# A change to a kernel

A Trainium2 kernel in raw Bass. Each change is traced through the code before it is run; then its result is given, and at the end why.

## The inputs

From the reference program:

~~~python
D_MODEL = 1024
BATCH = 1
SEQ = 256
DEPTH = 1
GRID_W = 64
CTX_LEN = 256
N_MIXERS = 2
MIXER_GDN = 0
MIXER_POOL = 1
N_DIRS = 2
GDN_HEADS = 8
GDN_HEAD_DIM = 128
GDN_KEY_DIM = GDN_HEADS * GDN_HEAD_DIM
GDN_VALUE_DIM = GDN_HEADS * GDN_HEAD_DIM
GDN_QKV_DIM = 2 * GDN_KEY_DIM + GDN_VALUE_DIM
GDN_AB_DIM = N_DIRS * 2 * GDN_HEADS
GDN_PROJ_DIM = GDN_QKV_DIM + GDN_VALUE_DIM + GDN_AB_DIM
CONV_W = 5
CHUNK = 64
POOL_WINDOWS = (2, 4, 8, 16)
POOL_GROUPS = len(POOL_WINDOWS)
POOL_GROUP_DIM = D_MODEL // POOL_GROUPS
N_EXPERTS = 16
EC_CAPACITY_FACTOR = 2
D_EXPERT = 2048
N_MOD = 6
RMS_EPS = 1e-6
DEPTH_2 = 2
Q_BLOCK = 128
D_RNN = 1024
N_RNN_BLOCKS = 8
RNN_BLOCK = D_RNN // N_RNN_BLOCKS
CONV_WIDTH = 4
LRU_C = 8.0
N_HEADS = 16
HEAD_DIM = 64
D_ATTN = N_HEADS * HEAD_DIM
D_FF = 2816
EPS = 1e-6
N_BRANCH = 2
OFF_LRU_X = 0
OFF_LRU_G = OFF_LRU_X + D_RNN
OFF_Q = OFF_LRU_G + D_RNN
OFF_K = OFF_Q + D_ATTN
OFF_V = OFF_K + D_ATTN
OFF_F = OFF_V + D_ATTN
def setup_inputs(seed=0):
    out = dict(first_inputs(seed))
    for name, value in second_inputs(seed + 1).items():
        if name != "x":
            out[name + "_2"] = value
    return out
def setup_inputs(seed=0):
    import zlib
    import numpy as np
    out = dict(_drawn_inputs(seed))
    spreads = {}
    factors = {'ctx': 4.091,
     'c_ctx': 8.0,
     'b_mod': 2.801,
     'norm_mix_g': 8.0,
     'norm_ffn_g': 8.0,
     'gdn_o_gain': 8.0,
     'g_ffn1_2': 4.462,
     'g_mix_2': 4.825,
     'b_gate_2': 8.0,
     'conv_b_2': 2.822,
     'b_a_2': 26.841,
     'b_x_2': 8.0,
     'g_q_2': 8.0,
     'g_k_2': 8.0,
     'g_ffn2_2': 5.088}
    for name, (base, spread) in spreads.items():
        noise = np.random.default_rng([zlib.crc32(name.encode()), seed]).standard_normal(out[name].shape)
        drawn = base * np.exp(spread * noise) if base else spread * noise
        out[name] = __import__('jax').numpy.asarray(drawn.astype(out[name].dtype))
    for name, factor in factors.items():
        out[name] = (out[name] * factor).astype(out[name].dtype)
    return out
~~~

## The kernel

This version passes the check below. Parts that the changes do not touch are left out, as marked.

~~~python
import math
from contextlib import ExitStack
import concourse.bass as bass
from concourse import mybir
ALU = mybir.AluOpType
ACT = mybir.ActivationFunctionType
F32 = mybir.dt.float32
AX_X = mybir.AxisListType.X
P = 128
D = 1024
KC = D // P
T = 256
NT = T // P
EPS = 1e-6
HEADS = 8
# ... lines 16 to 31 left out
C_TIE = 3
C_IOTA = 5
C_BD = 6
C_CAUSAL = 7
N_SHARED = 9
# ... lines 37 to 43 stand in the diff
        self.sem = {n: ctx.enter_context(nc.semaphore(f"{stage}_{n}")) for n in per_turn}
        self.made = {n: 0 for n in per_turn}
    def next(self, name):
        self.made[name] += 1
        return self.sem[name]
# ... lines 49 to 53 left out
def retire(nc, one, two, others):
    with nc.Block() as block:
        @block.sync
        def _(sp):
            for s in [*one.sem.values(), *two.sem.values(), *others]:
                sp.sem_clear(s)
class Turns:
    def __init__(self, nc, ctx, stage, per_turn):
        self.per = per_turn
        self.sem = {n: ctx.enter_context(nc.semaphore(f"{stage}_{n}")) for n in per_turn}
        self.made = {n: 0 for n in per_turn}
    def next(self, name):
        self.made[name] += 1
        return self.sem[name]
    def at(self, turn, name, count=None):
        return self.per[name] * turn + (self.per[name] if count is None else count)
# ... lines 70 to 72 left out
def first_block_mixer(nc, env):
    a = env.inputs
    with ExitStack() as ctx:
        def sb(name, shape):
            return ctx.enter_context(nc.sbuf_tensor(name, shape, F32))
        const = env.const
        ident = const[:, C_ID, :]
        ones = const[:, C_ONES, :]
        ring = env.ring
        ps = env.ps
        hT = env.hT
# ... lines 84 to 89 stand in the diff
        coef = sb("mix_coef", [P, 2, KC])
        cact = sb("c_act", [P, KC, 32])
        wab = sb("w_ab", [P, KC, 32])
        alog = sb("a_log_rows", [P, 16])
# ... lines 94 to 111 left out
        A = sb("A_blocks", [P, 2, 16, P])
        xrow = A[:].rearrange("p a u c -> p (a u c)").rearrange("p (n d) -> p n d", n=4)
# ... lines 114 to 121 left out
        space = ring[:, 0:2, :].rearrange("p s n -> p (s n)")
        oT = space[:, 0:2048].rearrange("p (h t) -> p h t", h=HEADS)
        S, W, vs, vn = (space[:, 2048 + 512 * n:2560 + 512 * n].rearrange("p (x c) -> p x c", x=4) for n in range(4))
        Y = space[:, 4096:6144].rearrange("p (u c) -> p u c", u=16)
# ... lines 126 to 142 stand in the diff
        s_mod = ctx.enter_context(nc.semaphore("w_mod_late_loaded"))
        s_w = [ctx.enter_context(nc.semaphore(f"w_head_{n}_loaded")) for n in "qkvz"]
        s_wo = [ctx.enter_context(nc.semaphore(f"w_out_{n}_loaded")) for n in range(2)]
# ... lines 146 to 151 stand in the diff
        pre = Turns(nc, ctx, "mix_pre", {
            "zeroed": 2, "vecT_ps": 1, "vecT": 1, "c_act": 1, "xT_ps": 4, "xT": 4, "xsum": 4, "mean": 1, "std": 1, "rstd": 1, "xn": 4,
            "xnT_ps": 8, "mod_rows": 1, "modT_ps": 1, "modT": 1, "coef": 1, "uT_d": 4, "uT_a": 4,
            "ab_ps": 1, "ab": 1, "abT_ps": 1, "gate_in": 1, "gabs": 1, "gneg": 1, "alog": 1, "glog": 1, "softp": 1, "beta": 1, "grate": 1,
            "gcum_ps": 1, "gcum": 1, "gtail": 1, "gexps": 1})
        hd = Turns(nc, ctx, "head", {
            "k_ps": 1, "qz_ps": 1, "v_ps": 1, "ktap": 1, "qtap": 1, "vtap": 1, "kconv": 1, "qconv": 1, "vconv": 1, "taps": 9,
            "ksilu": 1, "qsilu": 1, "vsilu": 1, "zsilu": 1, "sq": 2, "Tk_ps": 1, "ktok": 1, "ss_ps": 1, "mod_ps": 1, "mod_row": 1,
# ... lines 160 to 166 stand in the diff
        stage = ctx.enter_context(ExitStack())
        block = stage.enter_context(nc.Block())
        PAIRS = HEADS // 2
        CHAINS = [(hh, d) for hh in range(2) for d in range(2)]
# ... lines 171 to 177 left out
        def _(sp):
            for n in (2, 3, 0, 1):
                src = a["ctx"] if n < 2 else a["x"]
                sp.dma_start(xrow[:, n, :], src[0, (n % 2) * P:(n % 2 + 1) * P, :]).then_inc(s_x, 16)
            sp.dma_start(const[:], a["const"][:, 0:N_SHARED, :]).then_inc(s_vec, 16)
# ... lines 183 to 185 left out
            for name, n in rows:
                v = a[name]
                v = v if len(v.shape) == 1 else v.rearrange("a b -> (a b)")
                sp.dma_start(vrow[at:at + n, 0, :], v.rearrange("(n p) -> n p", p=P)).then_inc(s_vec, 16)
                at += n
            assert at == NV1
            sp.dma_start(vrow[0:120, 1, :], a["gdn_conv_w"][0].rearrange("w (n p) -> (w n) p", p=P)).then_inc(s_vec, 16)
# ... lines 193 to 195 left out
            def head_weights(h):
                for j in (1, 0, 3, 2):
# ... lines 198 to 200 left out
                    sp.dma_start(wh[:, :, j, :], w_in[:, :, j * D + h * P:j * D + (h + 1) * P]).then_inc(s_w[j], 16)
            def mod_slab(h):
# ... lines 203 to 205 left out
                sp.dma_start(ring[:, 4, :].rearrange("p (k n) -> p k n", k=KC), w_mod[:, :, n * 512:(n + 1) * 512]).then_inc(s_mod, 16)
            def blocks_in(p):
                sp.wait_ge(hd.sem["A"], hd.at(2 * p + 1, "A"))
                for b in range(4):
# ... lines 210 to 231 stand in the diff
                    sp.dma_start(masks[:], a["const"][:, N_SHARED:, :]).then_inc(s_ab, 16)
                    sp.dma_start(wab[:], w_in[:, :, 4096:4128]).then_inc(s_ab, 16)
                    sp.dma_start(alog[:], a["gdn_a_log"].rearrange("o d h -> o (d h)").to_broadcast((P, 16))).then_inc(s_ab, 16)
                    sp.dma_start(dtb[:], a["gdn_dt_bias"].rearrange("o d h -> o (d h)").to_broadcast((P, 16))).then_inc(s_ab, 16)
            head_weights(0)
            mod_slab(0)
# ... lines 238 to 243 stand in the diff
                    blocks_out((h - 3) // 2)
            sp.wait_ge(hd.sem["v_ps"], HEADS)
            sp.dma_start(ring[:, NR - 1, :].rearrange("p (k n) -> p k n", k=KC), w_out[:, :, 0:512]).then_inc(s_wo[0], 16)
            blocks_in(PAIRS - 1)
            sp.wait_ge(hd.sem["mod_ps"], HEADS)
            env.moe_prefetch(sp, 4, 5)
            blocks_out(PAIRS - 1)
            sp.dma_start(ring[:, 3, :].rearrange("p (k n) -> p k n", k=KC), w_out[:, :, 512:1024]).then_inc(s_wo[1], 16)
            sp.wait_ge(pr.sem["oT"], pr.at(PAIRS - 1, "oT"))
            env.moe_prefetch(sp, 1, 3)
            sp.wait_ge(s_h1, KC // 2)
            env.moe_prefetch(sp, NR - 1, NR)
            sp.wait_ge(s_h1, KC)
            env.moe_prefetch(sp, 0, 1)
            env.moe_prefetch(sp, 3, 4)
        @block.tensor
        def _(pe):
            def got(name, h, n=None):
                pe.wait_ge(hd.sem[name], hd.at(h, name, n))
            def gotp(name, p, n=None):
                pe.wait_ge(pr.sem[name], pr.at(p, name, n))
# ... lines 265 to 272 left out
            pe.wait_ge(s_vec, 16 * 9)
            nc.tensor.transpose(ps[7][:, 0:NV1], vrow[0:NV1, 0, :], const[0:NV1, C_ID, 0:NV1])
            nc.tensor.transpose(ps[7][:, 128:248], vrow[0:120, 1, :], const[0:120, C_ID, 0:120]).then_inc(pre.next("vecT_ps"), 1)
            pe.wait_ge(s_x, 16 * 4)
# ... lines 277 to 302 left out
            def project(out, j, tok0, start=True):
                for k in range(KC):
                    i = nc.tensor.matmul(out, wh[:, k, j, :], uT[:, k, tok0:2 * T], start=(start and k == 0), stop=(k == KC - 1),
                                         skip_group_check=True)
                return i
            def k_projected(h):
                pe.wait_ge(s_w[1], 16 * (h + 1))
# ... lines 310 to 314 left out
            def qz_projected(h):
                pe.wait_ge(s_w[0], 16 * (h + 1))
                pe.wait_ge(s_w[3], 16 * (h + 1))
# ... lines 318 to 328 left out
            def v_projected(h):
                pe.wait_ge(s_w[2], 16 * (h + 1))
# ... lines 331 to 351 left out
            def mod_late(h):
                pe.wait_ge(s_mod, 16 * (h + 1))
# ... lines 354 to 381 left out
            def tail(h):
                v_tokens(h)
                decay_rows(h)
                products(h)
            def head(h, before_tail=None):
                k_projected(h)
                if before_tail is not None:
                    tail(before_tail)
# ... lines 390 to 393 left out
                mod_late(h)
            def rows32(b):
                return slice(32 * b, 32 * b + 32)
            def cols32(b):
# ... lines 398 to 406 stand in the diff
                        for n, (d, src, dst) in enumerate(((0, 1, 0), (0, 3, 2), (1, 0, 1), (1, 2, 3))):
                            u = unit(d, hh, t)
# ... lines 409 to 422 stand in the diff
                        for d, b in ((0, 0), (0, 2), (1, 1), (1, 3)):
                            u = unit(d, hh, t)
                            nc.tensor.matmul(ps[2][rows32(b), at], X[rows32(b), u, cols32(b % 2)], G32[rows32(b), hh * 4 + t, :],
                                             start=True, stop=True, skip_group_check=True)
                        for d, b, dst in ((0, 0, 1), (1, 3, 2)):
                            u = unit(d, hh, t)
                            i = nc.tensor.matmul(ps[1][rows32(dst), at], G32[rows32(b), hh * 4 + t, :], X[rows32(b), u, cols32(b % 2)],
                                                 start=True, stop=True, skip_group_check=True)
# ... lines 431 to 433 left out
                lo, hi = slice(0, 64), slice(64, 128)
# ... lines 435 to 448 left out
            def scan(p):
                hb, par = last_head(p), p % 2
# ... lines 451 to 455 left out
                for c in range(4):
# ... lines 457 to 466 left out
                    for x, (hh, d) in enumerate(CHAINS):
# ... lines 468 to 470 left out
                        nc.tensor.matmul(ps[4 + x][:, 0:P], Y[:, unit(d, hh, t), :], W[:, x, :] if c else bv[:, par, hh, d, t, :],
                                         start=True, stop=True, skip_group_check=True).then_inc(pr.next("vn_ps"), 1)
                    for x, (hh, d) in enumerate(CHAINS):
# ... lines 474 to 478 left out
                        if c < 3:
                            nc.tensor.matmul(ps[4 + x][:, 0:P], ktok[:, par, hh, t, :], vs[:, x, :], start=True, stop=True, skip_group_check=True).then_inc(pr.next("S_ps"), 1)
# ... lines 481 to 494 left out
            pe.wait_ge(s_ab, 16 * 4)
# ... lines 496 to 509 left out
            nc.tensor.matmul(ps[4][:, 64:128], ones, grate[:].rearrange("p d t h -> p (d t h)"), start=False, stop=True, skip_group_check=True).then_inc(pre.next("gcum_ps"), 1)
# ... lines 511 to 530 left out
            pe.wait_ge(pr.sem["oT"], pr.at(PAIRS - 1, "oT"))
            pe.wait_ge(s_wo[0], 16)
            for m in range(KC):
                if m == 4:
                    pe.wait_ge(s_wo[1], 16)
# ... lines 536 to 539 left out
                i.then_inc(s_h1, 1)
        @block.scalar
        def _(act):
            def got(name, h, n=None):
                act.wait_ge(hd.sem[name], hd.at(h, name, n))
            def gotp(name, p, n=None):
                act.wait_ge(pr.sem[name], pr.at(p, name, n))
            act.wait_ge(s_x, 16 * 4)
# ... lines 548 to 553 left out
            act.wait_ge(pre.sem["zeroed"], 1)
            nc.scalar.activation(cact[:, :, 0:2].rearrange("p k c -> p c k"), vec[:, 0:16].rearrange("p (c k) -> p c k", c=2), ACT.Silu).then_inc(pre.next("c_act"), 1)
            act.wait_ge(env.slab_free, EARLY_MOD)
            nc.scalar.activation(ktok[:, 0, 0].rearrange("p t c -> p (t c)"), ps[4][:, :], ACT.Copy).then_inc(pre.next("mod_rows"), 1)
# ... lines 558 to 564 left out
            def tap(h, name, dst, bank, j, n):
                got(name + "_ps" if name != "q" else "qz_ps", h)
                w = 96 + 2 * 24 + j * 8 + h
                nc.scalar.activation(dst, ps[bank][:, 0:n], ACT.Copy, scale=vec[:, w:w + 1]).then_inc(hd.next(name + "tap"), 1)
            def k_begun(h):
                tap(h, "k", kT[:, h // 2 % 2, h % 2, :], 0, 1, 2 * T)
            def head(h, gates=None):
                par, hh = h // 2 % 2, h % 2
# ... lines 573 to 582 left out
                nc.scalar.activation(zs[:, par, hh].rearrange("p t c -> p (t c)"), ps[2][:, T:], ACT.Silu).then_inc(hd.next("zsilu"), 1)
# ... lines 584 to 593 left out
                nc.scalar.activation(ktok[:, par, hh].rearrange("p t c -> p (t c)"), ps[3][:, :], ACT.Copy).then_inc(hd.next("ktok"), 1)
                got("vconv", h)
# ... lines 596 to 599 left out
                nc.scalar.activation(mrow[:], ps[7][:, P:2 * P], ACT.Copy).then_inc(hd.next("mod_row"), 1)
                got("ss_ps", h)
                nc.scalar.activation(length[:, par, hh, :], ps[7][:, 0:6], ACT.Sqrt, bias=env.eps[:, 0:1]).then_inc(hd.next("length"), 1)
            def decays(h):
                for d in range(2):
                    got("arg", h, d + 1)
                    nc.scalar.activation(dec[:, d], dec[:, d], ACT.Exp, scale=-1.0).then_inc(hd.next("dec"), 1)
                got("argT", h)
# ... lines 608 to 613 stand in the diff
                nc.scalar.activation(X[64:96, 8:16, 32:64], ps[1][64:96, 0:256].rearrange("p (u c) -> p u c", u=8), ACT.Copy).then_inc(pr.next("XY32_a"), 1)
                gotp("Y64_ps", p)
                nc.scalar.activation(Y[0:64, 0:8, 64:128], ps[2][0:64, :].rearrange("p (u c) -> p u c", u=8), ACT.Copy).then_inc(pr.next("Y64_a"), 1)
                if p < PAIRS - 1:
                    decays(hb)
                for c in range(4):
                    for x, (hh, d) in enumerate(CHAINS):
                        t = tile_of(d, c)
                        gotp("vn_ps", p, 4 * c + x + 1)
                        if c < 3:
                            nc.scalar.activation(vs[:, x, :], ps[4 + x][:, 0:P], ACT.Copy, scale=gtail[:, 2 * p + hh, d, t:t + 1]).then_inc(pr.next("vs"), 1)
                        if c >= 2:
                            nc.scalar.activation(vn[:, x, :], ps[4 + x][:, 0:P], ACT.Copy).then_inc(pr.next("vn"), 1)
# ... lines 627 to 637 left out
            def outputs(p):
                for hh in range(2):
                    gotp("ogT_ps", p, hh + 1)
                    nc.scalar.activation(oT[:, 2 * p + hh, :], ps[(3, 1)[hh]][:, 0:T], ACT.Copy, scale=vec[:, 88:89]).then_inc(pr.next("oT"), 1)
# ... lines 642 to 651 left out
            nc.scalar.activation(ktok[:, 1, 0, 0, :], ps[5][:, 0:P], ACT.Copy).then_inc(pre.next("ab"), 1)
            act.wait_ge(s_ab, 16 * 4)
# ... lines 654 to 677 left out
        def _(dve):
            def got(name, h, n=None):
                dve.wait_ge(hd.sem[name], hd.at(h, name, n))
            def gotp(name, p, n=None):
                dve.wait_ge(pr.sem[name], pr.at(p, name, n))
# ... lines 683 to 687 left out
            nc.vector.tensor_scalar(stat[:, 2, :], stat[:, 0, :], 1.0 / D, EPS, ALU.mult, ALU.add).then_inc(pre.next("mean"), 1)
# ... lines 689 to 712 left out
            def conv(h, name, raw, bank, j, s):
# ... lines 714 to 716 left out
                for m, tap in enumerate((0, 1, 3, 4)):
                    off = tap - 2
                    lo, hi = max(0, -off), T - max(0, off)
# ... lines 720 to 731 left out
            def unit_cols(h):
                got("length", h)
                par, hh = h // 2 % 2, h % 2
# ... lines 735 to 738 left out
                nc.vector.reciprocal(inv[:, par, hh, :], length[:, par, hh, :]).then_inc(hd.next("cself"), 1)
                got("cself", h, 1)
                nc.vector.tensor_tensor(inv2[:, par, hh, :], inv[:, par, hh, :], inv[:, par, hh, :], ALU.mult).then_inc(hd.next("cself"), 1)
                nc.vector.tensor_tensor(dt(col[:, par, hh, 2, :]), beta[:, h], over_d(inv[:, par, hh, 0:4]), ALU.mult)
                got("cself", h, 2)
                nc.vector.tensor_tensor(dt(col[:, par, hh, 0, :]), beta[:, h], over_d(inv2[:, par, hh, 0:4]), ALU.mult).then_inc(hd.next("cself"), 1)
                got("cself", h, 3)
                nc.vector.tensor_tensor(dt(col[:, par, hh, 1, :]), dt(col[:, par, hh, 0, :]), gexp[:, h], ALU.mult).then_inc(hd.next("cols"), 1)
            def v_rows(h):
                par, hh = h // 2 % 2, h % 2
# ... lines 749 to 763 left out
            def blocks(h):
                par, hh = h // 2 % 2, h % 2
                got("kk_ps", h)
                for d in range(2):
                    got("dec", h, d + 1)
                    for t in range(4):
                        i = nc.vector.scalar_tensor_tensor(A[:, par, unit(d, hh, t), :], ps[3][:, t * P:(t + 1) * P], col[:, par, hh, 0, 4 * d + t:4 * d + t + 1], dec[:, d, t, :], ALU.mult, ALU.mult)
                i.then_inc(hd.next("A"), 1)
                got("kq_ps", h)
                got("decT", h)
                for d in range(2):
                    i = nc.vector.tensor_tensor(att[:, par, hh, d], ps[4][:, 0:T].rearrange("p (t c) -> p t c", t=2), decT[:, d], ALU.mult)
                i.then_inc(hd.next("att"), 1)
                for c in range(2):
                    i = nc.vector.tensor_tensor(modT[:, c, 16 + 4 * h:20 + 4 * h], ps[4][:, T:T + P].rearrange("p (q r) -> p r q", q=4)[:, c, :], vec[:, 32 + 4 * h:36 + 4 * h], ALU.add)
# ... lines 779 to 789 stand in the diff
                nc.vector.tensor_copy(X[32:64, 0:8, 0:32], ps[1][32:64, 0:256].rearrange("p (u c) -> p u c", u=8)).then_inc(pr.next("XY32_d"), 1)
                gotp("G64_ps", p)
                nc.vector.tensor_scalar(G64, ps[0][:, :].rearrange("p (u c) -> p u c", u=8), -1.0, None, ALU.mult).then_inc(pr.next("G64"), 1)
                if p < PAIRS - 1:
                    decay_args(hb)
                gotp("Y64_ps", p)
                nc.vector.tensor_copy(Y[64:128, 8:16, 0:64], ps[2][64:128, :].rearrange("p (u c) -> p u c", u=8)).then_inc(pr.next("Y64_d"), 1)
                if p < PAIRS - 1:
                    blocks(hb)
                for c in range(4):
                    if c > 0:
                        for x, (hh, d) in enumerate(CHAINS):
                            t = tile_of(d, c)
                            gotp("kS_ps", p, 4 * (c - 1) + x + 1)
                            nc.vector.scalar_tensor_tensor(W[:, x, :], ps[4 + x][:, 0:P], col[:, par, hh, 1, 4 * d + t:4 * d + t + 1], bv[:, par, hh, d, t, :], ALU.mult, ALU.subtract).then_inc(pr.next("W"), 1)
# ... lines 805 to 810 left out
                            nc.vector.tensor_copy(S[:, x, :], ps[4 + x][:, 0:P]).then_inc(pr.next("S"), 1)
                        else:
                            nc.vector.scalar_tensor_tensor(S[:, x, :], S[:, x, :], gtexp[:, 2 * p + hh, d, t:t + 1], ps[4 + x][:, 0:P], ALU.mult, ALU.subtract).then_inc(pr.next("S"), 1)
# ... lines 814 to 825 left out
                nc.vector.scalar_tensor_tensor(ostat[:, 1, :].rearrange("p (h t) -> p h t", h=2), ostat[:, 0, :].rearrange("p (h t) -> p h t", h=2), 1.0 / P, inv2[:, par, :, 4:6], ALU.mult, ALU.mult).then_inc(pr.next("omean"), 1)
# ... lines 827 to 829 left out
                nc.vector.scalar_tensor_tensor(ostat[:, 3, :].rearrange("p (h t) -> p h t", h=2), ostat[:, 2, :].rearrange("p (h t) -> p h t", h=2), float(P) ** -0.5, inv[:, par, :, 4:6], ALU.mult, ALU.mult).then_inc(pr.next("orec"), 1)
# ... lines 831 to 836 left out
            dve.wait_ge(s_ab, 16 * 4)
# ... lines 838 to 847 left out
            nc.vector.scalar_tensor_tensor(gl[:], gy[:], 0.0, gl[:], ALU.max, ALU.add).then_inc(pre.next("softp"), 1)
# ... lines 849 to 885 left out
            for m in range(KC):
                dve.wait_ge(s_h1, m // 2 * 2 + 2)
                i = nc.vector.scalar_tensor_tensor(hT[:, m, :], ps[4 + m // 2][:, (m % 2) * T:(m % 2 + 1) * T], modT[:, 0, 16 + m:17 + m], hT[:, m, :], ALU.mult, ALU.add)
            i.then_inc(env.stage_done, 1)
            dve.wait_ge(env.stage_done, 1)
        @block.gpsimd
        def _(pool):
            nc.gpsimd.memset(cact[:], 0.0).then_inc(pre.next("zeroed"), 1)
            pool.wait_ge(env.slab_free, 2)
# ... lines 895 to 918 stand in the diff
                pool.wait_ge(pr.sem["f_low"], pr.at(p, "f_low"))
                nc.gpsimd.tensor_copy(RT, R.rearrange("p i j -> p j i")).then_inc(pr.next("inverses"), 1)
        pre.close(1)
# ... lines 922 to 928 stand in the diff
def slabs_through(kind, j):
    return EARLY_MOD + GATE_UP_DOWN.index((kind, j)) + 1
def expert_slab(env, e, i):
    kind, j = GATE_UP_DOWN[i]
    w = env.inputs[{"g": "moe_w_gate", "u": "moe_w_up", "d": "moe_w_down"}[kind]][0]
    w = w[bass.ds(e, 1)].rearrange("o (k p) n -> p (o k) n", p=P)
    return w[:, j * 4:j * 4 + 4, :] if kind == "d" else w[:, j * 2:j * 2 + 2, :]
# ... lines 936 to 938 left out
def first_block_moe(nc, env):
    a = env.inputs
    with ExitStack() as ctx:
        def sb(name, shape):
            return ctx.enter_context(nc.sbuf_tensor(name, shape, F32))
        const, ring, ps, hT, modT, vec = env.const, env.ring, env.ps, env.hT, env.modT, env.vec
        ident = const[:, C_ID, :]
        ones = const[:, C_ONES, :]
        S = EXPERTS * CAP
# ... lines 948 to 969 left out
        s_wr = ctx.enter_context(nc.semaphore("w_router_loaded"))
        pre = Signals(nc, ctx, "moe_pre", {n: 0 for n in (
            "m_sq", "m_sum_ps", "m_root", "m_self", "m_uT", "logit_ps", "m_max", "m_exp", "m_aff", "utok_ps", "utok_out",
            "rank_rows_ps", "ranks", "picked", "xs_ps", "xs_out", "m_h2", "f_sq", "f_sum_ps", "f_root")})
# ... lines 974 to 1066 left out
        def _(act):
# ... lines 1068 to 1075 left out
            for n in range(4):
                act.wait_ge(pre.sem["utok_ps"], n + 1)
                nc.scalar.activation(utok[:, n // 2, (n % 2) * 512:(n % 2 + 1) * 512], ps[2 + n][:, :], ACT.Copy).then_inc(pre.next("utok_out"), 1)
            with act.Fori(0, EXPERTS) as e:
                act.wait_ge(ex.sem["gpT_ps"], ex.value(e, "gpT_ps", 1))
                nc.scalar.activation(gpT[:], ps[3][:, 256:512], ACT.Copy).then_inc(ex.next("gpT"), 1)
# ... lines 1082 to 1084 left out
                nc.scalar.activation(hidT[:].rearrange("p c s -> p (c s)"), ps[2][:, :], ACT.Copy).then_inc(ex.next("hidT"), 1)
# ... lines 1086 to 1091 left out
        def _(dve):
# ... lines 1093 to 1136 left out
            def choose(e, first):
                xcopy = nc.vector.tensor_copy(xe[:], xsT[:, :, bass.ds(e * CAP, CAP)] if not first else xsT[:, :, 0:CAP])
                for t in range(NT):
                    src = gpick[:, t, bass.ds(e, 1), :] if not first else gpick[:, t, 0:1, :]
# ... lines 1141 to 1191 left out
V_FFN, V_MIX, V_BG, V_CW, V_CB, V_BA, V_BX, V_LAM, V_GQ, V_GK, V_BF, NVL = (0, 96), 8, 16, 32, 64, 72, 80, 88, 104, 105, 106, 107
def layer_slab(env, layer, i):
    name, how, at, n = LAYER_PLAN[i]
# ... lines 1195 to 1203 left out
def second_block(nc, env, out):
    a = env.inputs
    with ExitStack() as ctx:
        def sb(name, shape):
            return ctx.enter_context(nc.sbuf_tensor(name, shape, F32))
        const, ring, ps, hT = env.const, env.ring, env.ps, env.hT
# ... lines 1210 to 1230 left out
        oT = qn
# ... lines 1232 to 1239 left out
        pre = Signals(nc, ctx, "out", {"rows_zero": 0, "lvecs_ps": 0, "lvecs": 0, "outT_ps": 0, "out_rows": 0})
# ... lines 1241 to 1290 left out
        def _(pe):
# ... lines 1292 to 1295 left out
            with pe.Fori(0, LAYERS) as l:
# ... lines 1297 to 1454 left out
                for t in range(NT):
                    i = nc.tensor.matmul(ps[6][:, t * AH:(t + 1) * AH], fg[:, 1, t * P:(t + 1) * P], ident[0:AH, 0:AH], start=(t == 0), stop=True,
                                         skip_group_check=True)
# ... lines 1458 to 1517 left out
        def bank_of_run(l, name, b, first_slab, before=0):
# ... lines 1519 to 1526 left out
        def _(act):
            with act.Fori(0, LAYERS) as l:
# ... lines 1529 to 1570 left out
                for n, (f, s, b) in enumerate(((ACT.Abs, 1.0, 0.0), (ACT.Exp, -1.0, 0.0), (ACT.Ln, 1.0, 1.0))):
                    src = fg[:, 0, :] if n == 0 else fg[:, 1, :]
# ... lines 1573 to 1599 left out
                def rx_out(which):
                    dst, bias, name, dn, s = ((r, V_BA, "ra_ps", "r", S_WA), (ig, V_BX, "ix_ps", "i", S_WX))[which]
# ... lines 1602 to 1670 left out
        def _(dve):
# ... lines 1672 to 1675 left out
            with dve.Fori(0, LAYERS) as l:
# ... lines 1677 to 1744 left out
                for b in range(8):
                    dve.wait_ge(ly.sem["qk_root"], ly.value(l, "qk_root", b + 1))
                    link(nc.vector.reciprocal(rnb[:], rnb[:]))
                    dst, g = (qn, V_GQ) if b < 4 else (kn, V_GK)
                    raw = qn[:, 2 * b:2 * b + 2, :] if b < 2 else two(ps[b % 4][:, :])
                    nc.vector.scalar_tensor_tensor(dst[:, 2 * (b % 4):2 * (b % 4) + 2, :], raw, vl[:, g:g + 1], two(rnb[:]), ALU.mult, ALU.mult).then_inc(ly.next("qk_norm"), 1)
                dve.wait_ge(env.slab_free, through(l, S_F))
                nc.vector.tensor_scalar(fg[:, 0, :], ps[6][0:AH, 0:T], vl[0:AH, V_BF:V_BF + 1], None, ALU.add).then_inc(ly.next("f_in"), 1)
# ... lines 1753 to 1781 left out
                def normed(p):
# ... lines 1783 to 1786 left out
                    nc.vector.tensor_tensor(sx[:, :, P:384], sx[:, :, P:384], m[:, 2, 1, :].unsqueeze(2).to_broadcast((P, 2, 2 * P)), ALU.mult).then_inc(ly.next("p_norm"), 1)
# ... lines 1788 to 1832 left out
                for b in range(4):
                    dve.wait_ge(*bank_of_run(l, "ya_ps", b, S_AO))
                    link(nc.vector.tensor_tensor(gates[:, 8 + 2 * b:10 + 2 * b, :], gates[:, 8 + 2 * b:10 + 2 * b, :], two(ps[4 + b][:, :]), ALU.mult))
                    nc.vector.tensor_tensor(xr[:, 2 * b:2 * b + 2, :], gates[:, 2 * b:2 * b + 2, :], gates[:, 8 + 2 * b:10 + 2 * b, :], ALU.add).then_inc(ly.next("m"), 1)
                for b in range(4):
                    dve.wait_ge(*bank_of_run(l, "wo_ps", b, S_WO))
                    nc.vector.tensor_tensor(hT[:, 2 * b:2 * b + 2, :], two(ps[b][:, :]), hT[:, 2 * b:2 * b + 2, :], ALU.add).then_inc(ly.next("res"), 1)
# ... lines 1840 to 1850 left out
def build(nc, inputs, out, stages="abc", dbg=None):
    env = Env()
    env.inputs = inputs
    with ExitStack() as ctx:
        env.ctx = ctx
        def sb(name, shape):
            return ctx.enter_context(nc.sbuf_tensor(name, shape, F32))
        env.const = sb("const_masks", [P, N_SHARED, P])
        env.ring = sb("slab_ring", [P, NR, SLAB])
# ... lines 1860 to 1863 left out
        env.ps = [ctx.enter_context(nc.psum_tensor(f"bank{i}", [P, 512], F32)) for i in range(8)]
        env.full = [ctx.enter_context(nc.semaphore(f"slot_full{i}")) for i in range(NR)]
        env.slab_free = env.ctx.enter_context(nc.semaphore("slab_free"))
        env.stage_done = env.ctx.enter_context(nc.semaphore("stage_done"))
        def load(eng, slot, src):
            k, n = src.shape[1], src.shape[2]
            eng.dma_start(env.ring[:, slot, 0:k * n].rearrange("p (k n) -> p k n", k=k), src).then_inc(env.full[slot], 16)
# ... lines 1871 to 1881 left out
        if dbg is not None:
            s = env.ctx.enter_context(nc.semaphore("dbg"))
# ... lines 1884 to 1888 left out
def constants():
    import numpy as np
    i = np.arange(P)[:, None]
    j = np.arange(P)[None, :]
    low, up = i > j, i < j
    big = np.float32(3e38) / 4
    out = np.zeros((P, N_CONST, P), np.float32)
# ... lines 1896 to 1899 left out
    out[:, C_BIG] = np.where(low, 0, big)
    out[:, C_BIG + 1] = np.where(up, 0, big)
    out[:, C_NEG] = np.where(i <= j, 0, -big)
    out[:, C_NEG + 1] = np.where(i >= j, 0, -big)
    out[:, C_ONES:C_TIE + 1] = 1
    out[:, C_BD] = i // HD == j // HD
# ... lines 1906 to 1911 stand in the diff
        "g_ffn1_2", "w_up1_2", "w_down1_2", "g_mix_2", "w_in_2", "b_gate_2", "conv_w_2", "conv_b_2", "w_a_2", "b_a_2",
        "w_x_2", "b_x_2", "lam_2", "g_q_2", "g_k_2", "b_forget_2", "w_lru_out_2", "w_attn_out_2", "w_o_2", "g_ffn2_2",
        "w_up2_2", "w_down2_2"]
def kernel(**inputs):
# ... lines 1916 to 1921 left out
    for name in _INS:
        arrays[f"in_{name}"] = _np.ascontiguousarray(inputs[name])
        aps[name] = nc.dram_tensor(f"in_{name}", arrays[f"in_{name}"].shape, _mybir.dt.float32, kind="ExternalInput").ap()
    arrays["in_masks"] = constants()
    aps["const"] = nc.dram_tensor("in_masks", arrays["in_masks"].shape, _mybir.dt.float32, kind="ExternalInput").ap()
# ... lines 1927 to 1930 left out
~~~

## The check

Each version is built for the chip and then run in the instruction-level simulator with its race detector on. The run must end, and the outputs must be finite and agree with the reference within bounds. A version can fail by a data race, a semaphore race, a deadlock, NaN or inf, wrong values, a read of memory that it has not written, or a refusal by the build. The simulator fills memory that was never written with NaN and refuses most reads of bytes that still belong to an earlier tile. The race detector takes semaphore waits and drains, with what follows from them, as order. Queue order serves between TensorE's matmuls and transposes, except in the row-tile case below; on another engine it does not order a compute instruction's write after an earlier compute instruction's read, whatever the distance. It also counts as data races, when nothing orders them, two engines on one PSUM bank and 32-partition quadrant, reads included; two matmuls from different row tiles of one tiling mode into one bank and quadrant; and two Pool instructions in which different Q7 cores both read or both write the same 16 partitions, the cores being counted from each operand's start partition. A wait on an engine's compute instruction covers its earlier compute instructions. Most reads of SBUF or PSUM bytes last written under another tensor's name are refused, padding included.

## Change 1, to the kernel above

~~~diff
--- before.py
+++ after.py
@@ -37,7 +37,8 @@
 C_TRIU, C_TRIL = 9, 10
 C_BIG = 11
 C_NEG = 13
-N_CONST = 15
+C_HALF = 15
+N_CONST = 16
 class Signals:
     def __init__(self, nc, ctx, stage, per_turn):
         self.per = per_turn
@@ -84,6 +85,7 @@
         modT = env.modT
         vec = env.vec
         masks = sb("mixer_masks", [P, N_CONST - N_SHARED, P])
+        half = masks[:, C_HALF - N_SHARED, :]
         vrow = sb("vec_rows", [P, 2, P])
         stat = sb("norm_stats", [P, 3, 4])
         uT = sb("uT", [P, KC, 2 * T])
@@ -126,17 +128,16 @@
         X = space[:, 6144:7168].rearrange("p (u c) -> p u c", u=16)
         o = space[:, 7168:7680].rearrange("p (h t c) -> p h t c", h=2, t=2)
         work = ring[:, 3, :]
-        F = work[0:64, 0:1024].rearrange("p (i j) -> p i j", i=32)
-        R = work[0:64, 1024:2048].rearrange("p (i j) -> p i j", i=32)
-        RT = work[0:64, 2048:3072].rearrange("p (i j) -> p i j", i=32)
-        outer = work[0:64, 3072:3072 + 256]
+        F, R, RT, FT = (work[:, 256 * n:256 * n + 256].rearrange("p (i j) -> p i j", i=16) for n in range(4))
+        outer = work[:, 1024:1088]
+        Xd, Yd, Gd = (work[:, 1088 + 512 * n:1600 + 512 * n].rearrange("p (u c) -> p u c", u=16) for n in range(3))
         G32 = space[:, 2560:2816].rearrange("p (u c) -> p u c", u=8)
         G64 = space[:, 3072:3584].rearrange("p (u c) -> p u c", u=8)
         ostat = sb("o_stats", [P, 4, 4])
         osq = sb("o_squares", [P, P])
         NV1 = 89
         fs_in = nc.dram_tensor("blocks_in", (4, 16, 4, 32, 32), F32, kind="Internal").ap()
-        fs_out = nc.dram_tensor("blocks_out", (4, 2, 64, 1024), F32, kind="Internal").ap()
+        fs_out = nc.dram_tensor("blocks_out", (2, 2, 16, 4, 32, 32), F32, kind="Internal").ap()
         s_vec = ctx.enter_context(nc.semaphore("small_loaded"))
         s_x = ctx.enter_context(nc.semaphore("x_loaded"))
         s_ab = ctx.enter_context(nc.semaphore("ab_loaded"))
@@ -146,6 +147,7 @@
         s_fsw = ctx.enter_context(nc.semaphore("blocks_written"))
         s_fsr = ctx.enter_context(nc.semaphore("blocks_read"))
         s_inw = ctx.enter_context(nc.semaphore("inverses_written"))
+        s_clr = ctx.enter_context(nc.semaphore("blocks_out_cleared"))
         s_xl = ctx.enter_context(nc.semaphore("x_blocks_loaded"))
         s_yl = ctx.enter_context(nc.semaphore("y_blocks_loaded"))
         s_h1 = ctx.enter_context(nc.semaphore("y_ps"))
@@ -160,7 +162,7 @@
             "length": 1, "cself": 3, "cols": 1, "Tv_ps": 1, "bv": 1, "kk_ps": 1, "kq_ps": 1, "rows_ps": 1,
             "arg": 2, "argT": 1, "dec": 2, "decT": 1, "A": 1, "att": 1, "modT": 1})
         pr = Turns(nc, ctx, "pair", {
-            "fs": 62, "inverses": 1, "f_low": 2, "r_zero": 1,
+            "fs": 30, "inverses": 1, "f_low": 3, "r_zero": 1, "G16_ps": 1, "G16_own": 2, "G16": 2, "XY16_ps": 1, "XY16_a": 1, "XY16_d": 1,
             "G32_ps": 1, "G32": 1, "XY32_ps": 1, "XY32_a": 1, "XY32_d": 1, "G64_ps": 1, "G64": 1, "Y64_ps": 1, "Y64_a": 1, "Y64_d": 1,
             "kS_ps": 12, "W": 12, "vn_ps": 16, "vs": 12, "vn": 8, "S_ps": 12, "S": 12, "oq": 2, "oqb": 2, "o_ps": 2, "o": 2, "osum": 4, "omean": 1, "oroot": 1,
             "orec": 2, "og": 2, "ogT_ps": 2, "oT": 2})
@@ -210,22 +212,33 @@
                     sp.dma_start(fs_in[p].rearrange("u b i j -> b i u j")[b], A[32 * b:32 * b + 32, p % 2, :, 32 * b:32 * b + 32]).then_inc(s_fsw, 16)
                 sp.wait_ge(s_fsw, 64 * (p + 1))
                 if p > 0:
-                    sp.wait_ge(s_inw, 32 * p)
-                low = fs_in[p].rearrange("u b i j -> (u b) (i j)")
-                sp.dma_start(F[0:32].rearrange("p i j -> p (i j)"), low[0:32, :]).then_inc(s_fsr, 16)
-                sp.dma_start(RT[32:64].rearrange("p i j -> p (i j)"), low[32:64, :]).then_inc(s_fsr, 16)
+                    sp.wait_ge(pr.sem["inverses"], pr.at(p - 1, "inverses"))
+                low = fs_in[p].rearrange("u b i j -> (u b) i j")
+                for d, dst in ((1, FT), (0, F)):
+                    for s in range(2):
+                        at = 64 * s + 32 * d
+                        sp.dma_start(dst[at:at + 32], low[32 * d:32 * d + 32, 16 * s:16 * s + 16, 16 * s:16 * s + 16]).then_inc(s_fsr, 16)
             def blocks_out(p):
                 sp.wait_ge(pr.sem["inverses"], pr.at(p, "inverses"))
-                sp.dma_start(fs_out[p, 0], R.rearrange("p i j -> p (i j)")).then_inc(s_inw, 16)
-                sp.dma_start(fs_out[p, 1], RT.rearrange("p i j -> p (i j)")).then_inc(s_inw, 16)
-                sp.wait_ge(s_inw, 32 * (p + 1))
+                if p == 0:
+                    sp.wait_ge(s_clr, 16)
                 if p > 0:
-                    sp.wait_ge(pr.sem["vn_ps"], pr.at(p - 1, "vn_ps"))
-                for d in range(2):
+                    sp.wait_ge(s_xl, 64 * p)
+                    sp.wait_ge(s_yl, 64 * p)
+                for v in range(2):
+                    to = fs_out[p % 2, v].rearrange("u b i j -> (u b) i j")
+                    for d in range(2):
+                        for s in range(2):
+                            at = 64 * s + 32 * d
+                            sp.dma_start(to[32 * d:32 * d + 32, 16 * s:16 * s + 16, 16 * s:16 * s + 16], (R if v == d else RT)[at:at + 32]).then_inc(s_inw, 16)
+                if p > 0:
+                    sp.wait_ge(pr.sem["XY16_ps"], pr.at(p - 1, "XY16_ps"))
+                    sp.wait_ge(pr.sem["XY16_a"], pr.at(p - 1, "XY16_a"))
+                    sp.wait_ge(pr.sem["XY16_d"], pr.at(p - 1, "XY16_d"))
+                sp.wait_ge(s_inw, 128 * (p + 1))
+                for v, dst, s_in in ((1, Yd, s_yl), (0, Xd, s_xl)):
                     for b in range(4):
-                        src = [fs_out[p, v, 32 * d:32 * d + 32].rearrange("(u b) (i j) -> b i u j", b=4, i=32)[b] for v in (d, 1 - d)]
-                        sp.dma_start(X[32 * b:32 * b + 32, 8 * d:8 * d + 8, (b % 2) * 32:(b % 2) * 32 + 32], src[0]).then_inc(s_xl, 16)
-                        sp.dma_start(Y[32 * b:32 * b + 32, 8 * d:8 * d + 8, 32 * b:32 * b + 32], src[1]).then_inc(s_yl, 16)
+                        sp.dma_start(dst[32 * b:32 * b + 32], fs_out[p % 2, v].rearrange("u b i j -> b i u j")[b]).then_inc(s_in, 16)
             for n in range(EARLY_MOD):
                 env.load(sp, n, w_mod[:, :, n * 512:(n + 1) * 512])
                 if n == 1:
@@ -238,6 +251,9 @@
             for h in range(1, HEADS):
                 head_weights(h)
                 mod_slab(h)
+                if h == 1:
+                    sp.wait_ge(pre.sem["zeroed"], 2)
+                    sp.dma_start(fs_out.rearrange("a v (u x) b i j -> (a v u) (x b i j)", x=1).rearrange("q (z n) -> (q z) n", z=2), Y.rearrange("p u c -> p (u c)")).then_inc(s_clr, 16)
                 if h % 2 == 0:
                     blocks_in(h // 2 - 1)
                 elif h >= 3:
@@ -398,9 +414,33 @@
                 return slice(32 * b, 32 * b + 32)
             def levels(p):
                 hb, par = last_head(p), p % 2
-                pe.wait_ge(s_xl, 128 * (p + 1))
-                pe.wait_ge(s_yl, 128 * (p + 1))
                 got("kconv", hb)
+                pe.wait_ge(s_yl, 64 * (p + 1))
+                for u in range(16):
+                    for b in range(4):
+                        i = nc.tensor.matmul(ps[0][rows32(b), 32 * u:32 * u + 32], A[rows32(b), par, u, cols32(b)], Yd[rows32(b), u, :],
+                                             start=True, stop=True, skip_group_check=True)
+                i.then_inc(pr.next("G16_ps"), 1)
+                if p < PAIRS - 1:
+                    tail(hb)
+                pe.wait_ge(s_xl, 64 * (p + 1))
+                if p == PAIRS - 1:
+                    gotp("oT", p - 1)
+                got("zsilu", hb)
+                got("qconv", hb)
+                got("vconv", hb)
+                for d in range(2):
+                    gotp("G16", p, d + 1)
+                    for u in range(8 * d, 8 * d + 8):
+                        for b in range(4):
+                            nc.tensor.matmul(ps[2][rows32(b), 32 * u:32 * u + 32], Xd[rows32(b), u, :], Gd[rows32(b), u, :],
+                                             start=True, stop=True, skip_group_check=True)
+                        for b in (0, 1, 2) if d == 0 else (1, 2, 3):
+                            i = nc.tensor.matmul(ps[1][rows32(b), 32 * u:32 * u + 32], Gd[rows32(b), u, :], Xd[rows32(b), u, :],
+                                                 start=True, stop=True, skip_group_check=True)
+                i.then_inc(pr.next("XY16_ps"), 1)
+                gotp("XY16_a", p)
+                gotp("XY16_d", p)
                 for hh in range(2):
                     for t in range(4):
                         at = slice((hh * 4 + t) * 32, (hh * 4 + t + 1) * 32)
@@ -409,14 +449,7 @@
                             i = nc.tensor.matmul(ps[0][rows32(dst), at], A[rows32(src), par, u, cols32(dst)], Y[rows32(src), u, cols32(src)],
                                                  start=True, stop=True, skip_group_check=True)
                 i.then_inc(pr.next("G32_ps"), 1)
-                if p < PAIRS - 1:
-                    tail(hb)
                 gotp("G32", p)
-                if p == PAIRS - 1:
-                    gotp("oT", p - 1)
-                got("zsilu", hb)
-                got("qconv", hb)
-                got("vconv", hb)
                 for hh in range(2):
                     for t in range(4):
                         at = slice((hh * 4 + t) * 32, (hh * 4 + t + 1) * 32)
@@ -608,6 +641,12 @@
                 nc.scalar.activation(decT[:], decT[:], ACT.Exp).then_inc(hd.next("decT"), 1)
             def pair(p):
                 hb, par = last_head(p), p % 2
+                gotp("XY16_ps", p)
+                if p:
+                    gotp("vn_ps", p - 1)
+                for b in range(4):
+                    i = nc.scalar.activation(Y[32 * b:32 * b + 32, :, 32 * b:32 * b + 32], ps[2][32 * b:32 * b + 32, :].rearrange("p (u c) -> p u c", u=16), ACT.Copy)
+                i.then_inc(pr.next("XY16_a"), 1)
                 gotp("XY32_ps", p)
                 for b in (0, 2):
                     nc.scalar.activation(Y[32 * b:32 * b + 32, 0:8, 32 * b + 32:32 * b + 64], ps[2][32 * b:32 * b + 32, 0:256].rearrange("p (u c) -> p u c", u=8), ACT.Copy)
@@ -779,11 +818,23 @@
                 i.then_inc(hd.next("modT"), 1)
             def pair(p):
                 hb, par = last_head(p), p % 2
-                gotp("G32_ps", p)
-                nc.vector.tensor_scalar(G32, ps[0][:, 0:256].rearrange("p (u c) -> p u c", u=8), -1.0, None, ALU.mult).then_inc(pr.next("G32"), 1)
+                gotp("G16_ps", p)
+                for d in range(2):
+                    g = Gd[:, 8 * d:8 * d + 8, :]
+                    nc.vector.tensor_tensor(g, ps[0][:, 256 * d:256 * d + 256].rearrange("p (u c) -> p u c", u=8), half[:, 32 * d:32 * d + 32].unsqueeze(1).to_broadcast((P, 8, 32)), ALU.mult).then_inc(pr.next("G16_own"), 1)
+                for d in range(2):
+                    g = Gd[:, 8 * d:8 * d + 8, :]
+                    gotp("G16_own", p, d + 1)
+                    nc.vector.tensor_tensor(g, g, half[:, 64:96].unsqueeze(1).to_broadcast((P, 8, 32)), ALU.add).then_inc(pr.next("G16"), 1)
                 if p < PAIRS - 1:
                     unit_cols(hb)
                     v_rows(hb)
+                gotp("XY16_ps", p)
+                for b, lo, hi in ((0, 0, 8), (1, 0, 16), (2, 0, 16), (3, 8, 16)):
+                    i = nc.vector.tensor_copy(X[32 * b:32 * b + 32, lo:hi, b % 2 * 32:b % 2 * 32 + 32], ps[1][32 * b:32 * b + 32, 32 * lo:32 * hi].rearrange("p (u c) -> p u c", u=hi - lo))
+                i.then_inc(pr.next("XY16_d"), 1)
+                gotp("G32_ps", p)
+                nc.vector.tensor_scalar(G32, ps[0][:, 0:256].rearrange("p (u c) -> p u c", u=8), -1.0, None, ALU.mult).then_inc(pr.next("G32"), 1)
                 gotp("XY32_ps", p)
                 for b in (1, 3):
                     nc.vector.tensor_copy(Y[32 * b:32 * b + 32, 8:16, 32 * b - 32:32 * b], ps[2][32 * b:32 * b + 32, 0:256].rearrange("p (u c) -> p u c", u=8))
@@ -895,24 +946,26 @@
             nc.gpsimd.memset(Y, 0.0)
             nc.gpsimd.memset(X, 0.0).then_inc(pre.next("zeroed"), 1)
             for p in range(PAIRS):
-                pool.wait_ge(s_fsr, 32 * (p + 1))
+                pool.wait_ge(s_fsr, 64 * (p + 1))
                 pool.wait_ge(pre.sem["zeroed"], 2)
                 if p:
-                    pool.wait_ge(s_inw, 32 * p)
+                    pool.wait_ge(s_inw, 128 * p)
                 flat = R.rearrange("p i j -> p (i j)")
                 nc.gpsimd.memset(flat, 0.0).then_inc(pr.next("r_zero"), 1)
                 pool.wait_ge(pr.sem["r_zero"], pr.at(p, "r_zero"))
-                nc.gpsimd.tensor_copy(F[32:64], RT[32:64].rearrange("p i j -> p j i")).then_inc(pr.next("f_low"), 1)
-                pool.wait_ge(pr.sem["f_low"], pr.at(p, "f_low", 1))
-                nc.gpsimd.memset(flat[:, 0:1024:33], 1.0).then_inc(pr.next("fs"), 1)
-                for j in range(31):
-                    m, n = 31 - j, j + 1
+                for s in range(2):
+                    at = 64 * s + 32
+                    nc.gpsimd.tensor_copy(F[at:at + 32], FT[at:at + 32].rearrange("p i j -> p j i")).then_inc(pr.next("f_low"), 1)
+                    pool.wait_ge(pr.sem["f_low"], pr.at(p, "f_low", s + 1))
+                nc.gpsimd.memset(flat[:, 0:256:17], 1.0).then_inc(pr.next("fs"), 1)
+                for j in range(15):
+                    m, n = 15 - j, j + 1
                     pool.wait_ge(pr.sem["fs"], pr.at(p, "fs", 2 * j + 1))
                     t = outer[:, 0:m * n].rearrange("p (m n) -> p m n", m=m)
-                    nc.gpsimd.tensor_tensor(t, F[:, j + 1:, j:j + 1].to_broadcast((64, m, n)), R[:, j:j + 1, 0:n].to_broadcast((64, m, n)), ALU.mult).then_inc(pr.next("fs"), 1)
+                    nc.gpsimd.tensor_tensor(t, F[:, j + 1:, j:j + 1].to_broadcast((P, m, n)), R[:, j:j + 1, 0:n].to_broadcast((P, m, n)), ALU.mult).then_inc(pr.next("fs"), 1)
                     pool.wait_ge(pr.sem["fs"], pr.at(p, "fs", 2 * j + 2))
                     i = nc.gpsimd.tensor_tensor(R[:, j + 1:, 0:n], R[:, j + 1:, 0:n], t, ALU.subtract)
-                    if j < 30:
+                    if j < 14:
                         i.then_inc(pr.next("fs"), 1)
                     else:
                         i.then_inc(pr.next("f_low"), 1)
@@ -922,7 +975,7 @@
         hd.close(HEADS)
         pr.close(PAIRS)
         stage.close()
-        retire(nc, pre, hd, [*pr.sem.values(), s_vec, s_x, s_ab, s_mod, *s_w, *s_wo, s_fsw, s_fsr, s_inw, s_xl, s_yl, s_h1])
+        retire(nc, pre, hd, [*pr.sem.values(), s_vec, s_x, s_ab, s_mod, *s_w, *s_wo, s_fsw, s_fsr, s_inw, s_xl, s_yl, s_clr, s_h1])
 GATE_UP_DOWN = (("g", 0), ("u", 0), ("g", 1), ("u", 1), ("g", 2), ("u", 2), ("g", 3), ("u", 3),
                 ("d", 0), ("d", 1), ("d", 2), ("d", 3))
 EXPERT_SLABS = len(GATE_UP_DOWN)
@@ -1906,6 +1959,9 @@
     out[:, C_CAUSAL + 1] = np.where(i >= j, 0, -big)
     out[:, C_TIE + 1] = low
     out[:, C_IOTA] = j
+    out[:, C_HALF, 0:32] = np.where((i % 32 < 16) & (j[:, 0:32] >= 16), -1, 0)
+    out[:, C_HALF, 32:64] = np.where((i % 32 >= 16) & (j[:, 0:32] < 16), -1, 0)
+    out[:, C_HALF, 64:96] = i % 32 == j[:, 0:32]
     return out
 _INS = ["x", "c", "ctx", "c_ctx", "w_mod", "b_mod", "norm_mix_g", "norm_ffn_g", "gdn_w_in", "gdn_conv_w", "gdn_a_log",
         "gdn_dt_bias", "gdn_o_gain", "gdn_w_out", "moe_w_router", "moe_w_gate", "moe_w_up", "moe_w_down", "final_g",
~~~

### Trace

1. The diff, hunk by hunk.
 - `C_HALF = 15`, `N_CONST = 16`: one more constant row.
 - `half`: the view `masks[:, 6, :]`.
 - `F, R, RT, FT` become 128-partition views of `ring[:, 3, :]`, 256 columns each. `outer` is 64 columns, and new `Xd, Yd, Gd` take 512 each in the same slot. `fs_out` becomes (2,2,16,4,32,32).
 - `s_clr` added. `pr` counts: `fs` 30, `f_low` 3, new `G16_*` and `XY16_*`.
 - sync: `blocks_in`, `blocks_out` rewritten, and a clearing DMA added at `h == 1`.
 - tensor: G16 into `ps[0]`, XY16 into `ps[2]` and `ps[1]`, `tail(hb)` moved earlier.
 - scalar and vector: copies into `Y` and `X`; `Gd` is formed.
 - gpsimd: a 16-wide recursion on 128 partitions.
 - `retire` gains `s_clr`; `constants` fills row 15.

2. Constants. `masks` is `[P, 16 - 9, P]` = 7 rows, and its load `a["const"][:, N_SHARED:, :]` also gives 7. Row 6 is `C_HALF`. The vector engine executes `dve.wait_ge(s_ab, 16 * 4)`, which covers the masks load, so `half` holds data.

3. Columns of slot 3. F 0-255, R 256-511, RT 512-767, FT 768-1023, outer 1024-1087, Xd 1088-1599, Yd 1600-2111, Gd 2112-2623. The slot takes `(k n)` with k = 8 and n = 512, so 4096 columns; everything fits. For j = 0, 7, 14 the outer product takes 15, 8*8 = 64 and 15 elements, so 64 is enough.

4. Pool counts. The diagonal memset makes `fs` 1. j = 0 waits 1, makes 2, waits 2, makes 3; j = 7 waits 15 and 16; j = 14 waits 29, makes 30, waits 30, then ends on `f_low`. Total 30 matches `"fs": 30`. `f_low` gets two copies and that last one: 3. The diagonal step 17 fits a 16 by 16 block. The diagonal memset follows `r_zero`, which is waited for.

5. `blocks_in`. Two d by two s give four DMAs of 16, so `s_fsr` is 64 per pair, as the pool's `64 * (p + 1)` expects. d = 0 lands in F at 0 and 64, d = 1 in FT at 32 and 96; the pool copies FT to F at 32 and 96. All of F is written. Reload for p > 0 waits for `inverses` of p-1, the last pool access.

6. The clearing DMA. `fs_out` has 2*2*16*4*32*32 = 262144 elements; the view is 64 by 4096, then 128 by 2048. Y is 16*128 = 2048 columns. The shapes agree. It waits `zeroed` 2. Could the scalar engine overwrite Y while it is being read? `blocks_out(0)` waits `s_clr` 16 before its first store, the loads of Yd come after that, PE waits `s_yl`, and XY16_a waits PE: closed.

7. `blocks_out` counts. Eight stores give 128 on `s_inw`; four loads each on `s_yl` and `s_xl` give 64. The waits are `128 * (p + 1)` and `64 * (p + 1)`, all full totals. For p = 1 the loads wait `XY16_ps` of p-0-1 = 0, so PE's reads of Xd and Yd for pair 0 are over.

8. PSUM. In G16 the row tile b writes quadrant b of `ps[0]`, and the XY16 products do the same in `ps[2]` and `ps[1]`, so no two row tiles meet in a quadrant there. G32 uses other row tiles in `ps[0]`, but PE first waits `XY16_a` and `XY16_d`, both of which follow the finished XY16. The vector read of `ps[0]` ended before `G16`, which PE waited for. Banks used inside the moved `tail(hb)` stand partly in lines left out; its vector partners `unit_cols` and `v_rows` run after `G16` is made, which needs only G16_ps, so no cycle shows.

9. X and Y across pairs. The scalar write of Y waits `vn_ps` of p-1, which covers the scan's reads of Y. The vector write of X waits `XY16_ps` of p, later in PE order than pair p-1's use of X. Both hold.

10. Who else uses slot 3? Formerly the inverses were loaded straight into X and Y, in slots 0 and 1, and slot 3 held only F, R, RT and `outer`. Now Xd, Yd and Gd sit in it. The sync queue ends with
 `blocks_out(PAIRS - 1)`
 `sp.dma_start(ring[:, 3, :].rearrange("p (k n) -> p k n", k=KC), w_out[:, :, 512:1024]).then_inc(s_wo[1], 16)`
 These two lines are adjacent and unchanged. Is the slot free at that point?

11. Trace for p = 3. `blocks_out(3)` waits `inverses`, then `s_xl` 192 and `s_yl` 192 (pairs 0 to 2), issues eight stores, waits `XY16_*` of pair 2, waits `s_inw` 512, and issues four loads to Yd and four to Xd. It returns with no wait for `s_yl` 256 or `s_xl` 256. The next instruction writes all 4096 columns of slot 3 on 128 partitions, columns 1088-2111 included. The `s_inw` wait protects R and RT only; it says nothing about the loads just issued.

12. The Trainium skill, on its DMA page, states that two DMAs through the same engine are not ordered and that only the completion semaphore orders them. So the loads of Xd and Yd and the weight load are two unordered writes of the same bytes. Besides, PE reads Yd for G16 of pair 3 after `s_yl` 256, the vector engine writes Gd at columns 2112-2623, and PE reads Xd and Gd for XY16. None of these comes before the weight load by any wait: `sp.wait_ge(pr.sem["oT"], ...)` stands after it.

13. Remaining place: `retire` lists `s_clr`, which is completed and waited for in `blocks_out(0)`. Nothing there.

14. Weighing. The earlier pairs' counts and orders close. The overwrite of slot 3 at the last pair is unordered on every schedule, and wrong values would only follow from it. The forecast is a data race, between the `w_out` load into `ring[:, 3, :]` and the Xd, Yd and Gd accesses of pair 3.

Verdict before the run: it fails with a data race (chance of passing: 4 in 100).

### Result

The version failed with a data race.

~~~text
RaceCondition: Single-core race (core 0)
WRITE(slab_ring) without proper synchronization with prior op WRITE(slab_ring) that updates y_blocks_loaded to 208, but this WRITE only waited on y_blocks_loaded >= 192. Both are SDMA packets (numbered per (queue, engine) ring, over the whole run, in the order their producers registered them): prior is packets on HWDGE queue of SP (qSPDynamicHW) engines 0,1,2,3,4,5,6,7,8,9,10,11,12,13,14,15 (#152 on engine 0); current is packets on HWDGE queue of SP (qSPDynamicHW) engines 0,1,2,3,4,5,6,7,8,9,10,11,12,13,14,15 (#160 on engine 0): the two DMAs spray these bytes over their engines differently (or [cut]
Prior Instruction I-277 :  SP DMACopy wait:S[inverses_written]>=512 out=[dt.float32@slab_ring_set+13888:[[24576, 32], [32, 16], [1, 32]]] in=[dt.float32@blocks_out_set+196608:[[32, 32], [4096, 16], [1, 32]]] queue=qSPDynamicHW mode=Copy oob_is_err=True cce_op=AluOpType.bypass single_packet=False ant_dge_precooked=True  update:S[y_blocks_loaded]+=16
Current Instruction I-285 :  SP DMACopy out=[dt.float32@slab_ring_set+12288:[[24576, 128], [512, 8], [1, 512]]] in=[dt.float32@in_gdn_w_out_set+512:[[1024, 128], [131072, 8], [1, 512]]] queue=qSPDynamicHW mode=Copy oob_is_err=True cce_op=AluOpType.bypass single_packet=False ant_dge_precooked=True  update:S[w_out_1_loaded]+=16
~~~

## Trying a fix

Steps 11 and 12 found this. Offset 12288 is slot 3's column 0, and 13888 is column 1600, `Yd`; I-277 raises `y_blocks_loaded` to 208, past the awaited 192. The `w_out` load must follow pair 3's last slot-3 reads, which `XY16_ps` marks.

~~~diff
--- before.py
+++ after.py
@@ -265,4 +265,5 @@
             env.moe_prefetch(sp, 4, 5)
             blocks_out(PAIRS - 1)
+            sp.wait_ge(pr.sem["XY16_ps"], pr.at(PAIRS - 1, "XY16_ps"))
             sp.dma_start(ring[:, 3, :].rearrange("p (k n) -> p k n", k=KC), w_out[:, :, 512:1024]).then_inc(s_wo[1], 16)
             sp.wait_ge(pr.sem["oT"], pr.at(PAIRS - 1, "oT"))
~~~

PE raises `XY16_ps` to 4 only after waiting for `s_yl` 256, `s_xl` 256 and both `G16` steps, so one wait covers the eight loads, the `Gd` writes and all reads of `Xd`, `Yd` and `Gd`. `inverses` and `s_inw` 512 already cover the rest. No printed wait before XY16 needs this weight load, so a deadlock is unlikely. A fault hidden in left-out lines is the main risk. Chance of passing: 87 in 100.

The patched version passed the check.

The run confirms that the one wait removes the reported race and that no deadlock or second fault shows in the simulator; the patched version was not run on a chip. It cures the fault, because `XY16_ps` of the last pair follows every access to `Xd`, `Yd` and `Gd`. It gives up the overlap of the second `w_out` load with that pair's block loads, G16 and XY16.

## Why change 1 failed

The rule is that a load may overwrite bytes of a slot only after every earlier write of them, by a DMA or by an engine, has landed and their last readers are done. Before the change, the inverses went to `X` and `Y` in slot 1, and `inverses` with `sp.wait_ge(s_inw, 32 * (p + 1))` covered everything in slot 3.

A chip could compute wrong values (not run): the Trainium skill's DMA page says that being on one queue does not order a later DMA after an earlier DMA's write, and that the full semaphore count does. PE could multiply weights as blocks.

The trace in hindsight. The forecast was right, and by the reported cause. Steps 10 to 12 decided it, and their argument holds. Step 12's further conflicts, with PE's reads and the vector writes of `Gd`, are real in the code but not in the message; the same added wait covers them. Step 10 is loose where it says that the sync queue "ends with" the two quoted lines, since waits and `env.moe_prefetch` loads follow them. It is also wrong to place `X` and `Y` in slots 0 and 1: both lie in columns 4096 to 7167 of `space`, and a slot takes 4096 columns, so both are in slot 1. The argument does not change. Steps 2 and 8 lean on left-out lines: where the `s_ab` wait stands relative to the vector `pair` calls, and the banks inside `tail`. The patched version shows that neither fails in the simulator.

To carry over. When a change moves new DMA destinations into a ring slot, find the next load that refills that slot and check that its waits, directly or through an instruction that itself waited, place it after those DMAs' full semaphore counts and after the last engine reads and writes of the bytes it overwrites. The waits that the old contents needed may not be enough.
